# A change to a kernel

A Trainium2 kernel in Tile. Each change is traced through the code before it is run; then its result is given, and at the end why.

## The inputs

From the reference program:

~~~python
D_MODEL = 1024
BATCH = 1
SEQ = 512
DEPTH = 1
GLA_HEADS = 4
GLA_DK = 64
GLA_DV = 128
GLA_LOWRANK = 16
GLA_TAU = 16.0
GLA_CHUNK = 64
MOBA_HEADS = 8
MOBA_DH = 64
MOBA_BLOCK = 256
MOBA_TOPK = 3
MOBA_QCHUNK = 128
REL_BUCKETS = 32
REL_MAX_DIST = 128
MEM_LEN = 256
MEM_HEADS = 4
MEM_DH = 128
N_GROUPS = 4
EXPERTS_PER_GROUP = 8
N_EXPERTS = N_GROUPS * EXPERTS_PER_GROUP
TOPK_IN_GROUP = 2
D_EXPERT = 512
MOE_BLOCK = 128
EPS = 1e-6
GLA_QK = GLA_HEADS * GLA_DK
GLA_V = GLA_HEADS * GLA_DV
MOBA_W = MOBA_HEADS * MOBA_DH
MEM_W = MEM_HEADS * MEM_DH
IN_SPLITS = (GLA_QK, GLA_QK, GLA_V, GLA_V, GLA_LOWRANK, MOBA_W, MOBA_W, MOBA_W, D_MODEL, D_MODEL)
D_IN = sum(IN_SPLITS)
SPLIT_POINTS = tuple(sum(IN_SPLITS[:i + 1]) for i in range(len(IN_SPLITS) - 1))
kernel_name = 'hybrid_gla_moba_hmoe_block'
_drawn_inputs = setup_inputs
def setup_inputs(seed: int = 0) -> dict:
    key = jax.random.key(seed)
    ks = jax.random.split(key, 26)
    f32 = jnp.float32
    L = DEPTH
    def nrm(k, shape, scale):
        return jax.random.normal(k, shape, f32) * scale
    def gain(k, shape):
        return 1.0 + 0.02 * jax.random.normal(k, shape, f32)
    return {
        'x': nrm(ks[0], (BATCH, SEQ, D_MODEL), 1.0),
        'mem': nrm(ks[1], (BATCH, MEM_LEN, D_MODEL), 1.0),
        'g_mem': gain(ks[2], (D_MODEL,)),
        'rel_bias': nrm(ks[3], (REL_BUCKETS, MOBA_HEADS), 0.5),
        'g_mix': gain(ks[4], (L, D_MODEL)),
        'w_in': nrm(ks[5], (L, D_MODEL, D_IN), D_MODEL ** -0.5),
        'w_alpha_up': nrm(ks[6], (L, GLA_LOWRANK, GLA_QK), GLA_LOWRANK ** -0.5),
        'b_alpha': nrm(ks[7], (L, GLA_QK), 0.1),
        'g_gla_head': gain(ks[8], (L, GLA_HEADS, GLA_DV)),
        'w_proj_gla': nrm(ks[9], (L, GLA_V, D_MODEL), GLA_V ** -0.5),
        'w_proj_moba': nrm(ks[10], (L, MOBA_W, D_MODEL), MOBA_W ** -0.5),
        'w_out': nrm(ks[11], (L, D_MODEL, D_MODEL), D_MODEL ** -0.5),
        'g_cross': gain(ks[12], (L, D_MODEL)),
        'w_cq': nrm(ks[13], (L, D_MODEL, MEM_W), D_MODEL ** -0.5),
        'w_ckv': nrm(ks[14], (L, D_MODEL, 2 * MEM_W), D_MODEL ** -0.5),
        'w_co': nrm(ks[15], (L, MEM_W, D_MODEL), MEM_W ** -0.5),
        'g_moe': gain(ks[16], (L, D_MODEL)),
        'w_router_group': nrm(ks[17], (L, D_MODEL, N_GROUPS), D_MODEL ** -0.5),
        'b_router_group': nrm(ks[18], (L, N_GROUPS), 0.01),
        'w_router_expert': nrm(ks[19], (L, D_MODEL, N_EXPERTS), D_MODEL ** -0.5),
        'b_router_expert': nrm(ks[20], (L, N_EXPERTS), 0.01),
        'w_exp_gate': nrm(ks[21], (L, N_EXPERTS, D_MODEL, D_EXPERT), D_MODEL ** -0.5),
        'w_exp_up': nrm(ks[22], (L, N_EXPERTS, D_MODEL, D_EXPERT), D_MODEL ** -0.5),
        'w_exp_down': nrm(ks[23], (L, N_EXPERTS, D_EXPERT, D_MODEL), D_EXPERT ** -0.5),
        'g_final': gain(ks[24], (D_MODEL,)),
    }
def setup_inputs(seed=0):
    import zlib
    import numpy as np
    out = dict(_drawn_inputs(seed))
    spreads = {}
    factors = {'g_mem': 6.391,
     'g_gla_head': 3.826,
     'g_cross': 8.0,
     'b_router_group': 22.688,
     'b_router_expert': 26.8,
     'g_final': 8.145,
     'g_moe': 8.0}
    for name, (base, spread) in spreads.items():
        noise = np.random.default_rng([zlib.crc32(name.encode()), seed]).standard_normal(out[name].shape)
        drawn = base * np.exp(spread * noise) if base else spread * noise
        out[name] = __import__('jax').numpy.asarray(drawn.astype(out[name].dtype))
    for name, factor in factors.items():
        out[name] = (out[name] * factor).astype(out[name].dtype)
    return out
~~~

## The kernel

This version passes the check below. Parts that the changes do not touch are left out, as marked.

~~~python
import math
from contextlib import ExitStack
from itertools import islice
import numpy as np
import concourse.bass as bass
import concourse.tile as tile
from concourse import mybir
from concourse._compat import with_exitstack
F32 = mybir.dt.float32
F32R = mybir.dt.float32r
BF16 = mybir.dt.bfloat16
I32 = mybir.dt.int32
U8 = mybir.dt.uint8
U32 = mybir.dt.uint32
AF = mybir.ActivationFunctionType
ALU = mybir.AluOpType
AX = mybir.AxisListType
P = 128
T = 512
NT = T // P
D = 1024
KD = D // P
NE = 32
CAP = 64
ESTR = 512
NX = (2 * T) // CAP
MASKED = -1.0e30
LOWEST = -3.0e38
EPS = 1e-6
def _t5_buckets():
    n = np.arange(256)
    nf = np.maximum(n, 1).astype(np.float32)
    large = 16 + (np.log(nf / np.float32(16)) / np.float32(math.log(8.0)) * np.float32(16)).astype(np.int32)
    large = np.minimum(large, 31)
    return np.where(n < 16, n, large)
def _shape_constants():
    p = np.arange(P)
    tri = ((p[:, None] <= p[None, :]) & (p[:, None] // 64 == p[None, :] // 64)).astype(np.float32)
    upper = (p[:, None] < p[None, :]).astype(np.float32)
    jcode = np.array([ESTR * e + s for e in range(4) for s in range(CAP)], np.float32)
    e512 = np.arange(NE, dtype=np.float32) * ESTR
    row = np.concatenate([jcode, e512, np.arange(NE, dtype=np.float32), np.arange(NX, dtype=np.float32)])
    keep = np.concatenate(
        [np.eye(P, dtype=np.float32), np.tile(row, (P, 1)), (p % CAP).astype(np.float32)[:, None]], axis=1
    )
    onehot = np.zeros((P, 256), np.float32)
    bucket = _t5_buckets()
    for u in range(256):
        onehot[bucket[255 - u], u] += 1.0
        onehot[31, u] -= 1.0
    early = np.concatenate([tri, upper, onehot], axis=1)
    return np.ascontiguousarray(keep), np.ascontiguousarray(early)
C_KEEP, C_EARLY = _shape_constants()
def bcast_rows(ap, n):
    return bass.AP(tensor=ap.tensor, offset=ap.offset, ap=[[0, P], [1, n]])
@with_exitstack
def block_kernel(ctx, tc, x, mem, g_mem, rel_bias, g_mix, w_in, w_alpha_up, b_alpha, g_gla_head, w_proj_gla,
# ... lines 58 to 61 left out
    V, S, G, PE, SY = nc.vector, nc.scalar, nc.gpsimd, nc.tensor, nc.sync
# ... lines 63 to 66 left out
    cp = ctx.enter_context(tc.tile_pool(name="cp", bufs=1))
    bp = ctx.enter_context(tc.tile_pool(name="bp", bufs=NB))
    mp = ctx.enter_context(tc.tile_pool(name="mp", bufs=MB))
    sp = ctx.enter_context(tc.tile_pool(name="sp", bufs=4))
    pp = ctx.enter_context(tc.tile_pool(name="pp", bufs=8, space=bass.MemoryType.PSUM))
    dp = ctx.enter_context(tc.tile_pool(name="dp", bufs=1, space=bass.MemoryType.DRAM))
    ctx.enter_context(tc.manual_schedule(engines=MANUAL))
    def blk(name, shape, dt=F32):
        return bp.tile([P] + list(shape), dt, tag="b", name=name)
    packed = []
    def med(name, shape, dt=F32, parts=P):
        if packed and name in ("oha", "hid"):
            return packed[0](shape)
        return mp.tile([parts] + list(shape), dt, tag="m", name=name)
    def small(name, shape, dt=F32, bufs=4):
        return sp.tile([P] + list(shape), dt, tag=f"s_{name}", name=name, bufs=bufs)
    def ps(name, shape, parts=P):
        return pp.tile([parts] + list(shape), F32, tag="p", name=name)
    def cut(b):
        at = [0]
        def take(shape, dt=F32):
            size = math.prod(shape) * mybir.dt.size(dt) // 4
            o, at[0] = at[0], at[0] + size
            ap = b[:, o:at[0]]
            if dt != F32:
                ap = ap.bitcast(dt)
            return ap.rearrange("p (a b) -> p a b", b=shape[-1]) if len(shape) > 1 else ap
        return take
    def rows2(name, n, w=T, dt=F32):
        per = 1024 // w
        b = [blk(f"{name}{i}", [per, w], dt) for i in range(-(-n // per))]
        return [b[k // per][:, k % per, :] for k in range(n)]
    def hilo(name, n=KD, w=T):
        return rows2(name + "h", n, w, F32R), rows2(name + "l", n, w, F32R)
    def f(ap):
        return ap.bitcast(F32)
    def mm3(o, lh, ll, rh, rl, first, last):
        PE.matmul(o, lh, rh, start=first, stop=False)
        PE.matmul(o, lh, rl, start=False, stop=False)
        PE.matmul(o, ll, rh, start=False, stop=last)
    def mm(o, l, r, first=True, last=True, **kw):
        PE.matmul(o, l, r, start=first, stop=last, **kw)
    def tcol(t):
        return slice(t * P, (t + 1) * P)
    marks = set()
    def weave(main, fill):
        for req in main:
            if isinstance(req, str):
                while req not in marks:
                    next(fill)
            else:
                while req > 0:
                    step = next(fill, None)
                    if step is None:
                        break
                    req -= step
    def drain(*gens):
        for g in gens:
            for _ in g:
                pass
    def chain(*gens):
        for g in gens:
            yield from g
    plan, loaded, ready, used = [], [], [], [0]
    def wview(w):
        return w.rearrange("(k p) n -> p k n", p=P)
    def add_feat(w, c0, nt):
        for i in range(nt):
            plan.append((wview(w)[:, :, c0 + i * P:c0 + (i + 1) * P], KD, P))
    def add_rows(w, c0, n, kparts=(4, 4)):
        kk = 0
        for kn in kparts:
            plan.append((wview(w)[:, kk:kk + kn, c0:c0 + n], kn, n))
            kk += kn
# ... lines 141 to 164 left out
    def split(hi, lo, src, eng=V):
        S.activation(hi, src, AF.Copy)
        eng.tensor_tensor(lo, src, f(hi), op=ALU.subtract)
    def wload(n):
        while len(loaded) < min(n, len(plan)):
            src, k, w = plan[len(loaded)]
            raw = blk("wraw", [k, w])
            SY.dma_start(raw, src)
            loaded.append(raw)
    def wsplit(n, eng=V):
        wload(n)
        while len(ready) < min(n, len(plan)):
            _, k, w = plan[len(ready)]
            hi, lo = blk("whi", [k, w], F32R), blk("wlo", [k, w], F32R)
            split(hi, lo, loaded[len(ready)], eng)
            ready.append((hi, lo))
    def wnext(k, n):
        i = used[0]
        assert plan[i][1:] == (k, n), (i, plan[i][1:], k, n)
        used[0] += 1
        wload(i + 1 + AHEAD)
        wsplit(i + 1 + SAHEAD)
        return ready[i]
    keep = cp.tile([P, C_KEEP.shape[1]], F32, name="keep")
    x_in = [blk(f"xi{t}", [D]) for t in range(NT)]
    g_row = bp.tile([1, D], F32, tag="b", name="g_row")
    SY.dma_start(g_row, g_mix)
    for c in range(2):
        SY.dma_start(x_in[0][:, 512 * c:512 * c + 512], x[0:P, 512 * c:512 * c + 512])
    SY.dma_start(keep[:, 0:P], c_keep[:, 0:P])
    wload(1)
    SY.dma_start(x_in[1], x[P:2 * P, :])
    wload(5)
    for t in range(2, NT):
        SY.dma_start(x_in[t], x[t * P:(t + 1) * P, :])
    SY.dma_start(keep[:, P:], c_keep[:, P:])
    ident = keep[:, 0:128]
    jc = keep[:, 128:384]
    e512 = keep[:, 384:416]
    e32 = keep[:, 416:448]
    ix = keep[:, 448:448 + NX]
    pslot = keep[:, 448 + NX:449 + NX]
    first, route = cut(blk("first", [D])), cut(blk("route", [D]))
    early = first([512])
    SY.dma_start(early, c_early)
    tri = early[:, 0:128]
    wup = first([256])[0:17, :]
    SY.dma_start(wup[0:16, :], w_alpha_up)
    SY.dma_start(wup[16:17, :], b_alpha.rearrange("(a d) -> a d", a=1))
    relb = first([8])[0:32, :]
    SY.dma_start(relb, rel_bias)
    neghalf = cp.tile([P, 4], F32, name="neghalf")
    ones_b = cp.tile([P, P], BF16, name="ones_b")
    V.memset(ones_b, 1.0)
    V.memset(neghalf, -0.5)
    ones_r = med("ones_r", [P])
    V.memset(ones_r, 1.0)
    upper = route([P], BF16)
    e4 = route([NE], BF16)
    gmask = first([4, P], U8)
    def keep_warm(n):
        o = ps("warm", [P])
        for _ in range(n):
            mm(o, ones_b, ones_b)
    S.activation(small("warm", [1]), neghalf[:, 0:1], AF.Silu)
    keep_warm(WARM[0])
# ... lines 231 to 236 left out
    def rms_scale(rows, eng=S):
        junk = blk("junk", [D])
        ss = small("ss", [1])
        ms = small("ms", [1])
        if eng is V:
            V.tensor_tensor_reduce(out=junk, in0=rows, in1=rows, scale=1.0 / D, scalar=EPS, op0=ALU.mult, op1=ALU.add,
                                   accum_out=ms)
        else:
            S.activation(junk, rows, AF.Square, accum_out=ss)
            V.tensor_scalar(ms, ss, 1.0 / D, EPS, op0=ALU.mult, op1=ALU.add)
        r = small("rr", [1])
        G.tensor_tensor(r, ms, neghalf[:, 0:1], op=ALU.pow)
        return r
    def norm_rows(rows, gain):
        return scaled_rows(rows, rms_scale(rows), gain)
    def scaled_rows(rows, r, gain):
        xr = blk("xr", [D])
        V.scalar_tensor_tensor(xr, rows, r, gain, op0=ALU.mult, op1=ALU.mult)
        return xr
    class Feat:
        def __init__(self, name, n=KD, w=T):
            self.per = 1024 // w
            self.hb = [blk(f"{name}h{i}", [self.per, w], F32R) for i in range(n // self.per)]
            self.lb = [blk(f"{name}l{i}", [self.per, w], F32R) for i in range(n // self.per)]
            self.hi = [self.hb[k // self.per][:, k % self.per, :] for k in range(n)]
            self.lo = [self.lb[k // self.per][:, k % self.per, :] for k in range(n)]
        def put(self, k0, cols, src):
            parts = [((k0 + j) // self.per, src[:, j:j + self.per, :]) for j in range(0, src.shape[1], self.per)]
            for b, part in parts:
                S.activation(self.hb[b][:, :, cols], part, AF.Copy)
            for b, part in parts:
                V.tensor_tensor(self.lb[b][:, :, cols], part, f(self.hb[b][:, :, cols]), op=ALU.subtract)
    def to_feat(xr, dst, t, between=lambda: None):
        for h in range(2):
            if h:
                between()
            t_ps = ps("tps", [4, P])
            for j in range(4):
                PE.transpose(t_ps[:, j, :], xr[:, (4 * h + j) * P:(4 * h + j + 1) * P], ident)
            dst.put(4 * h, tcol(t), t_ps)
    def feat(o, wh, wl, xh, xl, us=0.65):
        nk = len(xh)
        for k in range(nk):
            mm3(o, wh[:, k, :], wl[:, k, :], xh[k], xl[k], k == 0, k == nk - 1)
            yield us
    def in_feat(n, evac, src, mark=None, w=T):
        for i in range(n):
            wh, wl = wnext(KD, P)
            o = ps("fo", [w])
            yield from feat(o, wh, wl, src.hi, src.lo, 0.65 * w / T)
            evac(i, o)
        marks.add(mark)
# ... lines 289 to 305 left out
    junk = blk("junk", [2, 512])
    S.activation(junk[:, 0], x_in[0][:, 0:512], AF.Square, scale=1.0 / math.sqrt(D), accum_out=ssq[:, 0:1])
    V.tensor_tensor_reduce(out=junk[:, 1], in0=x_in[0][:, 512:], in1=x_in[0][:, 512:], scale=1.0 / D, scalar=EPS,
                           op0=ALU.mult, op1=ALU.add, accum_out=ssq[:, 1:2])
# ... lines 310 to 359 left out
    tbd = dp.tile([8, P, 384], F32, name="tbd")
    tbias = []
    def load_bias():
        SY.dma_start(tbd, tb.rearrange("h (a u) -> h a u", a=1).to_broadcast([8, P, 384]))
        tbias.extend(rows2("tbias", 8, 256))
        tap = tbd[:, :, :]
        for h in range(8):
            SY.dma_start(tbias[h], bass.AP(tensor=tap.tensor, offset=tap.offset + 127 + P * 384 * h,
                                           ap=[[383, P], [1, 256]]))
# ... lines 369 to 387 left out
    def queries(i, o):
        rows = rows2(f"qm{i}", 2, dt=F32R)
        for a, own in enumerate(halves):
            S.activation(rows[a][own], o[own], AF.Copy, scale=0.125)
        for a, own in enumerate(halves):
            V.scalar_tensor_tensor(rows[a][halves[1 - a]], o[own], 0.125, f(rows[a][own]), op0=ALU.mult,
                                   op1=ALU.subtract)
            qmT.append(rows[a])
    def project():
        yield from in_feat(2, lambda i, o: S.activation(qk[2 + i], o, AF.Copy), hT)
        yield from in_feat(2, lambda i, o: S.activation(qk[i], o, AF.Copy, scale=0.125), hT, mark="qk")
        for j in range(2):
            yield from in_rows(256, lambda t, o: S.activation(vg[t][:, 256 * j:256 * j + 256], o, AF.Copy), hT)
        marks.add("v")
        yield from in_feat(4, keys, hT)
        yield from in_feat(4, queries, hT)
        vm.extend(rows2("vm", NT))
        for j in range(2):
            yield from in_rows(256, lambda t, o: S.activation(vm[t][:, 256 * j:256 * j + 256], o, AF.Copy), hT)
    gla_out = []
    def gla():
        at_ps = ps("at_ps", [T], parts=16)
        for t in range(NT):
            PE.transpose(at_ps[:, tcol(t)], alr[:, t, :], ident)
        alrT = med("alrT", [T], parts=17)
        G.memset(alrT, 1.0)
        V.tensor_copy(alrT[0:16, :], at_ps)
        ghb = med("ghb", [512])
        SY.dma_start(ghb, bcast_rows(g_gla_head, 512))
        yield 2.0
        loga = blk("loga", [NT, 256])
        zz, ab = [], []
        for i in range(2):
# ... lines 421 to 423 left out
            zz.append(z_ps.rearrange("p a b -> p (a b)"))
            ab.append(med("tmp", [512]))
            S.activation(ab[i], zz[i], AF.Abs)
        for i in range(2):
# ... lines 428 to 435 left out
        yield "qk"
        q3, k4s, decs, st = [None] * 2, [None] * 2, [None] * 2, [None] * 2
        def c3(ap):
            return ap.rearrange("p (c t) -> p c t", t=64)
        for hp in range(2):
# ... lines 441 to 443 left out
            b_sb, dm, q1, k2 = rows2(f"gw{hp}", 4)
            q3[hp] = med("q3", [512])
            k4s[hp] = k4 = med("k4", [512])
            S.activation(b_sb, b_ps, AF.Copy, scale=1.0 / 16.0)
            bv = c3(b_sb)
            V.tensor_tensor(c3(dm), bv, bv[:, :, 31:32].to_broadcast([P, 8, 64]), op=ALU.subtract)
            S.activation(q1, dm, AF.Exp)
            S.activation(k2, dm, AF.Exp, scale=-1.0)
            V.tensor_tensor(q1, qk[hp], q1, op=ALU.mult)
            V.tensor_tensor(k2, qk[2 + hp], k2, op=ALU.mult)
            V.tensor_tensor(c3(dm), bv[:, :, 63:64].to_broadcast([P, 8, 64]), bv, op=ALU.subtract)
            S.activation(k4, dm, AF.Exp)
            V.tensor_tensor(k4, qk[2 + hp], k4, op=ALU.mult)
            decs[hp] = dec = small("dec", [8], bufs=2)
            S.activation(dec, bv[:, :, 63], AF.Exp)
            S.activation(q3[hp], b_sb, AF.Exp)
            V.tensor_tensor(q3[hp], qk[hp], q3[hp], op=ALU.mult)
            yield 6.0
            for half in range(2):
                sl = slice(64 * half, 64 * half + 64)
                a_ps = ps("a_ps", [NT, P])
                for t in range(NT):
                    mm(a_ps[:, t, :], k2[sl, tcol(t)], q1[sl, tcol(t)])
# ... lines 467 to 469 left out
            for t in range(NT):
                PE.transpose(kr_ps[:, t, :], k4[:, tcol(t)], ident)
            kr = med("kr", [NT, P])
            V.tensor_copy(kr, kr_ps)
            yield GF[hp]
# ... lines 475 to 483 left out
            for c in range(7):
                kv = kv_ps[c % 2][:, c // 2, :]
                if c == 0:
                    V.tensor_copy(st[hp][:, 1, :], kv)
                else:
                    V.scalar_tensor_tensor(st[hp][:, c + 1, :], st[hp][:, c, :], dec[:, c:c + 1], kv, op0=ALU.mult,
                                           op1=ALU.add)
            yield 2.0
        for t in range(NT):
            G.tensor_tensor(rg[t], rg[t], ghb, op=ALU.mult)
        def finish(t, ot):
            t_ps = ps("ogt", [4, P])
            for h in range(4):
                PE.transpose(t_ps[:, h, :], ot[:, h, :], ident)
            og.put(0, tcol(t), t_ps)
# ... lines 499 to 501 left out
        for t in range(NT):
            o_ps = [ps(f"o_ps{half}", [2, P]) for half in range(2)]
            sq = med("tmp", [4, P])
            for half in range(2):
                sl = slice(64 * half, 64 * half + 64)
# ... lines 507 to 520 left out
            G.tensor_tensor(rr, ss, neghalf, op=ALU.pow)
            ot = med("ot", [4, P])
            for h in range(4):
                V.scalar_tensor_tensor(ot[:, h, :], o_ps[h % 2][:, h // 2, :], rr[:, h:h + 1], rg[t][:, tcol(h)],
# ... lines 525 to 538 left out
    def gates():
        for z in (zg, zm):
            z.extend(rows2("z", 8))
            yield from in_feat(8, lambda i, o: S.activation(z[i], o, AF.Copy), hT)
    def moba():
        def scores(hp, i):
            L = (i + 1) * P
# ... lines 546 to 569 left out
        def normalise(i, res):
            for pr, sm in res:
                if i > 1:
                    V.tensor_tensor(sm[:, 0:1], sm[:, 0:1], sm[:, 1:2], op=ALU.add)
                ri = small("ri", [1])
                V.reciprocal(ri, sm[:, 0:1])
                V.tensor_scalar(pr[:, 0:(i + 1) * P], pr[:, 0:(i + 1) * P], ri, None, op0=ALU.mult)
        def transposed(i, res):
            pts = []
            for pr, _ in res:
                t_ps = ps("ptp", [i + 1, P])
                for j in range(i + 1):
                    PE.transpose(t_ps[:, j, :], pr[:, tcol(j)], ident)
                pt = med("pt", [i + 1, P])
                S.activation(pt, t_ps, AF.Copy)
                pts.append(pt)
            return pts
        def values(hp, i, pts, o_ps):
            for j in range(i + 1):
                for half in range(2):
                    h = 2 * hp + half
                    sl = slice(64 * half, 64 * half + 64)
                    mm(o_ps[sl, tcol(i)], vm[j][:, h * 64:(h + 1) * 64], pts[half][:, j, :], j == 0, j == i,
                       skip_group_check=True)
        items = [(hp, i) for hp in range(4) for i in range(NT)]
        prev, o_ps = None, {}
        def finish(hp, i, pts):
            if i == 0:
                o_ps[hp] = ps("mo_ps", [T])
            values(hp, i, pts, o_ps[hp])
            if i == NT - 1:
                split(om.hi[hp], om.lo[hp], o_ps[hp])
        for hp, i in items:
# ... lines 603 to 650 left out
        def part(o, t, ks):
            for k in ks:
                mm3(o, mT.hi[k][:, tcol(t)], mT.lo[k][:, tcol(t)], wos[k // 2][0][:, k % 2, :],
                    wos[k // 2][1][:, k % 2, :], k == 0, k == KD - 1)
# ... lines 655 to 696 left out
    gcol = cp.tile([P, KD], F32, name="gcol")
    V.tensor_copy(gcol, gps)
    V.tensor_tensor(wr, wr, gcol.rearrange("p (k a) -> p k a", a=1).to_broadcast([P, KD, 40]), op=ALU.mult)
    SC = 1.0 / math.sqrt(128.0)
# ... lines 701 to 705 left out
    def c_scores(t):
        sc_c[t] = [ps("cs_ps", [2, 256]) for hh in range(2)]
        for h in range(4):
            mm(sc_c[t][h // 2][:, h % 2, :], qc[h][:, tcol(t)], kc[:, h, :])
    def c_exp(t):
        pr_c[t] = []
        for s_ps in sc_c.pop(t):
            nm = small("nm2", [2])
            V.tensor_reduce(nm, s_ps, axis=AX.X, op=ALU.max)
            V.tensor_scalar(nm, nm, -SC, None, op0=ALU.mult)
            pr = med("prc", [2, 256])
            sm = small("sm2", [2])
            for a in range(2):
                S.activation(pr[:, a, :], s_ps[:, a, :], AF.Exp, bias=nm[:, a:a + 1], scale=SC,
                             accum_out=sm[:, a:a + 1])
            pr_c[t].append((pr, sm))
    def c_normalise(t):
        for pr, sm in pr_c[t]:
            ri = small("ri2", [2])
            V.reciprocal(ri, sm)
            for a in range(2):
                V.tensor_scalar(pr[:, a, :], pr[:, a, :], ri[:, a:a + 1], None, op0=ALU.mult)
    def c_transpose(t):
        pt_c[t] = ptc = blk("ptc", [4, 2, P])
        for hh, (pr, _) in enumerate(pr_c.pop(t)):
            t_ps = ps("ptc_ps", [4, P])
            for a in range(2):
                for j in range(2):
                    PE.transpose(t_ps[:, 2 * a + j, :], pr[:, a, tcol(j)], ident)
            S.activation(ptc[:, 2 * hh:2 * hh + 2].rearrange("p a j q -> p (a j) q"), t_ps, AF.Copy)
    def c_values(t):
        ptc = pt_c.pop(t)
        o_ps = ps("co_ps", [4, P])
        for h in range(4):
            for j in range(2):
                mm(o_ps[:, h, :], vc[:, j, tcol(h)], ptc[:, h, j, :], j == 0, j == 1)
        oc[t] = med("och", [4, P], F32R), med("ocl", [4, P], F32R)
        split(*oc[t], o_ps)
    def c_out(t, c):
# ... lines 745 to 756 left out
    def c_residual(t, c):
        xs = x_sb[t][:, 512 * c:512 * c + 512]
        V.tensor_tensor(xs, x2o.pop((t, c)), xs, op=ALU.add)
        junk = med("sqj", [512])
        S.activation(junk, xs, AF.Square, scale=1.0 / math.sqrt(D), accum_out=ssq[t][:, c:c + 1])
    def c_feat(t, h):
        t_ps = ps("hx_ps", [4, P])
        for j in range(4):
            PE.transpose(t_ps[:, j, :], x_sb[t][:, (4 * h + j) * P:(4 * h + j + 1) * P], ident)
        S.activation(hx[t][:, 4 * h:4 * h + 4, :], t_ps, AF.Copy)
    def c_logits(t):
        l_ps = ps("l_ps", [40])
        for k in range(KD):
            mm(l_ps, hx[t][:, k, :], wr[:, k, :], k == 0, k == KD - 1)
        V.scalar_tensor_tensor(lg[:, t, :], l_ps, r2[t], rbias, op0=ALU.mult, op1=ALU.add)
    def c_scale(t):
        ms = small("ms", [1])
        V.scalar_tensor_tensor(ms, ssq[t][:, 0:1], EPS, ssq[t][:, 1:2], op0=ALU.add, op1=ALU.add)
        r2[t] = small("rr", [1])
        G.tensor_tensor(r2[t], ms, neghalf[:, 0:1], op=ALU.pow)
    def c_high(t):
        S.activation(xrh[t], x_sb[t], AF.Copy, scale=r2[t])
    def c_low(t, cs=(0, 1)):
        for c in cs:
            h = slice(512 * c, 512 * c + 512)
            V.scalar_tensor_tensor(xrl[t][:, h], x_sb[t][:, h], r2[t], f(xrh[t][:, h]), op0=ALU.mult, op1=ALU.subtract)
    def load_gate_up(e):
        for q in range(4):
            for w in (w_exp_gate, w_exp_up):
                b = blk("we", [2, 512])
                SY.dma_start(b, wexp(w, e, 2 * q, 2 * q + 2))
                yield b
    def load_down(e):
        for q in range(4):
            b = blk("we", [D])
            SY.dma_start(b.rearrange("p (k n) -> p k n", k=1), wexp(w_exp_down, e, q, q + 1))
            yield b
# ... lines 794 to 796 left out
    def eload(n):
        while eloads[0] < min(n, 12 * NE):
            e = eloads[0] // 12
            blocks[e].append(next(experts[e]))
            eloads[0] += 1
    def wexp(w, e, k0, k1):
        if isinstance(e, int):
            return w[0][e].rearrange("(k p) n -> p k n", p=P)[:, k0:k1, :]
        return w[0][e].rearrange("a (k p) n -> p (a k) n", p=P)[:, k0:k1, :]
    def rt(name, shape, dt=F32):
        return cp.tile([P] + list(shape), dt, name="rt_" + name)
    def bc(ap, shape):
        return ap.to_broadcast([P] + shape)
    gl = lg[:, :, 0:4]
    top = [route([NT, 8]) for i in range(3)]
    gm, m1, m2 = (m[:, :, 0:1] for m in top)
    OH = [route([NT, NE]) for i in range(2)]
    OHb = rt("OHb", [NT, NE], BF16)
    code = rt("code", [NT, 2])
    def first_max(i, vals, t):
        V.max(top[i][:, t, :], vals)
        at = small("at", [8], U32, bufs=2)
        V.max_index(at, top[i][:, t, :], vals)
        pos = small("pos", [1], bufs=2)
        V.tensor_copy(pos, at[:, 0:1])
        return pos
    def c_route(t):
        g = first_max(0, lg[:, t, 0:8], t)
        pen = small("pen", [4, 1], bufs=2)
        V.tensor_scalar(pen[:, :, 0], e32[:, 0:4], g, MASKED, op0=ALU.not_equal, op1=ALU.mult)
        el = small("el", [NE], bufs=1)
        V.tensor_tensor(el.rearrange("p (g j) -> p g j", g=4), lg[:, t, 8:40].rearrange("p (g j) -> p g j", g=4),
                        bc(pen, [4, 8]), op=ALU.add)
        V.tensor_scalar(OH[0][:, t, :], e32, first_max(1, el, t), None, op0=ALU.is_equal)
        el2 = small("el2", [NE], bufs=1)
        V.scalar_tensor_tensor(el2, OH[0][:, t, :], MASKED, el, op0=ALU.mult, op1=ALU.add)
        V.tensor_scalar(OH[1][:, t, :], e32, first_max(2, el2, t), None, op0=ALU.is_equal)
        V.tensor_tensor(OHb[:, t, :], OH[0][:, t, :], OH[1][:, t, :], op=ALU.add)
    def c_code(t):
        rk_ps = ps("rk_ps", [NE])
        mm(rk_ps, ones_b, e4, True, False)
        for s in range(t):
            mm(rk_ps, ones_b, OHb[:, s, :], False, False)
        mm(rk_ps, upper, OHb[:, t, :], False, True)
        for i in range(2):
            junk = small("rkj", [NE], bufs=1)
            V.tensor_tensor_reduce(out=junk, in0=rk_ps, in1=OH[i][:, t, :], scale=1.0, scalar=0.0, op0=ALU.mult,
                                   op1=ALU.add, accum_out=code[:, t, i:i + 1])
    def tile_hots(oh, rel, t, ns, a=None):
        a = med("oha", [ns]) if a is None else a
        V.tensor_scalar(a, jc[:, 0:ns], rel[:, t, 0:1], None, op0=ALU.is_equal)
        V.scalar_tensor_tensor(oh[:, t, :], jc[:, 0:ns], rel[:, t, 1:2], a, op0=ALU.is_equal, op1=ALU.add)
    def c_gather_part(t, kk, q):
        for a in range(2):
            mm(g0[kk][:, a, :], (xrh, xrl)[q][t][:, tcol(2 * kk + a)], oh[:, t, :], t == 0 and a == 0 and q == 0,
               t == NT - 1 and q == 1, skip_group_check=True)
    def c_gather(t, kks=range(KD // 2)):
        for kk in kks:
            if t == 0:
                g0[kk] = ps("g_ps", [2, 4 * CAP])
            for q in range(2):
                if not (t == NT - 1 and q == 0):
                    c_gather_part(t, kk, q)
            if t == NT - 1:
                k = 2 * kk
                S.activation(xT[k], g0[kk][:, 0, :], AF.Copy, scale=gcol[:, k:k + 1])
                V.tensor_scalar(xT[k + 1], g0[kk][:, 1, :], gcol[:, k + 1:k + 2], None, op0=ALU.mult)
    ge, gs, ex, den = (route([NT, n]) for n in (4, 1, 1, 1))
    wts = rt("wts", [NT, 2])
    sid = rt("sid", [NE])
    cw = []
    def c_weights():
        V.tensor_tensor(ge, gl, bc(gm, [NT, 4]), op=ALU.subtract)
        V.tensor_tensor(ex, m2, m1, op=ALU.subtract)
        S.activation(ge, ge, AF.Exp)
        S.activation(ex, ex, AF.Exp)
        V.tensor_reduce(gs, ge, axis=AX.X, op=ALU.add)
        V.scalar_tensor_tensor(den, ex, 1.0, gs, op0=ALU.add, op1=ALU.mult)
        V.reciprocal(wts[:, :, 0:1], den)
        V.tensor_tensor(wts[:, :, 1:2], wts[:, :, 0:1], ex, op=ALU.mult)
        V.tensor_scalar(sid, e512, pslot, None, op0=ALU.add)
    def c_bcast():
        cw.extend(blk(f"cw{q}", [2, T]) for q in range(2))
        for q, src in enumerate((code, wts)):
            for i in range(2):
                b_ps = ps("cb_ps", [T])
                for t in range(NT):
                    PE.transpose(b_ps[:, tcol(t)], bc(src[:, t, i:i + 1], [P]), ident)
                S.activation(cw[q][:, i, :], b_ps, AF.Copy)
                yield
    g0, oh = {}, blk("oh", [NT, 4 * CAP], F32R)
    xT = rows2("xT", KD, 4 * CAP)
    vgen = chain(*(in_rows(256, lambda t, o, j=j: S.activation(vc[:, t, 256 * j:256 * j + 256], o, AF.Copy), mn, nt=2)
                   for j in range(2)))
# ... lines 891 to 898 left out
    drain(vgen)
    wco.extend(wnext(2, 512) for _ in range(2))
    eload(PRE[0])
    c_transpose(0)
    c_scores(2)
    c_transpose(1)
    c_values(0)
    wco.extend(wnext(2, 512) for _ in range(2))
    c_scores(3)
    c_exp(2)
    for t in range(NT):
        c_out(t, 0)
        if t:
            c_route(t - 1)
        else:
            c_normalise(2)
        c_residual(t, 0)
        c_out(t, 1)
        c_residual(t, 1)
        if t + 1 < NT:
            c_values(t + 1)
        else:
            eload(PRE[2])
            c_gather(0, [2, 3])
# ... lines 923 to 925 left out
        if t:
            c_code(t - 1)
            tile_hots(oh, code, t - 1, 4 * CAP)
        if t == NT - 1:
            c_gather(1, LATE[0])
# ... lines 931 to 948 left out
    c_code(NT - 1)
    tile_hots(oh, code, NT - 1, 4 * CAP)
    c_low(NT - 1)
    for kk in range(KD // 2):
# ... lines 953 to 957 left out
    def spill_list():
        ct_ps = ps("ct_ps", [NE])
        for t in range(NT):
            mm(ct_ps, ones_b, OHb[:, t, :], t == 0, t == NT - 1)
        extra = rt("extra", [NE])
        V.tensor_scalar(extra, ct_ps, float(CAP), None, op0=ALU.is_gt)
        for j in range(2, T // CAP):
            V.scalar_tensor_tensor(extra, ct_ps, float(CAP * j), extra, op0=ALU.is_gt, op1=ALU.add)
        yield
        cum = [rt(f"cum{i}", [NE]) for i in range(2)]
# ... lines 968 to 973 left out
        yield
        le = med("le", [NX, NE])
        cum_b = bc(cum.rearrange("p (a n) -> p a n", a=1), [NX, NE])
        V.tensor_tensor(le, cum_b, bc(ix.rearrange("p (x a) -> p x a", a=1), [NX, NE]), op=ALU.is_le)
        xe = rt("xe", [NX])
        V.tensor_reduce(xe, le, axis=AX.X, op=ALU.add)
        yield
        V.tensor_tensor(le, cum_b, le, op=ALU.mult)
        xb = rt("xb", [NX])
        V.tensor_reduce(xb, le, axis=AX.X, op=ALU.max)
        yield
        V.tensor_tensor(xb, ix, xb, op=ALU.subtract)
        V.tensor_scalar(xb, xb, 1.0, float(CAP), op0=ALU.add, op1=ALU.mult)
        V.scalar_tensor_tensor(xb, xe, float(ESTR), xb, op0=ALU.mult, op1=ALU.add)
        xi = rt("xi", [1 + NX], I32)
        V.tensor_copy(xi[:, 0:1], cum[:, NE - 1:NE])
        V.tensor_scalar(xi[:, 1:1 + NX], xe, float(NE - 1), None, op0=ALU.min)
        spilled.extend((xi, xb))
    def group_hots(g):
        rel = small("rel", [NT, 2], bufs=2)
        V.tensor_scalar(rel, code, -float(4 * ESTR * g), None, op0=ALU.add)
        oh = blk("oh", [NT, 4 * CAP], F32R)
        for t in range(NT):
            tile_hots(oh, rel, t, 4 * CAP)
        return oh
    def gather(oh, xT, ns):
        for k in range(KD):
            o = ps("g_ps", [ns])
            for t in range(NT):
                for q, src in enumerate((xrh, xrl)):
                    mm(o, src[t][:, tcol(k)], oh[:, t, :], t == 0 and q == 0, t == NT - 1 and q == 1)
            S.activation(xT[k], o, AF.Copy, scale=gcol[:, k:k + 1])
            yield
    def slot_rows(codes):
        ot = med("ot", [T], F32R)
        oa = med("oa", [T])
        V.tensor_scalar(oa, cw[0][:, 0, :], codes, None, op0=ALU.is_equal)
        V.scalar_tensor_tensor(ot, cw[0][:, 1, :], codes, oa, op0=ALU.is_equal, op1=ALU.add)
        ws = small("ws", [2])
        for i in range(2):
            V.scalar_tensor_tensor(oa, cw[0][:, i, :], codes, cw[1][:, i, :], op0=ALU.is_equal, op1=ALU.mult,
                                   accum_out=ws[:, i:i + 1])
        V.tensor_tensor(ws[:, 0:1], ws[:, 0:1], ws[:, 1:2], op=ALU.add)
        return ot, ws
    def gate_up(g_ps, k, xk, w):
        for c in range(2):
            for q in range(2):
                mm(g_ps[64 * c:64 * c + 64, q, :], xk, w[2 * (k // 2) + q][:, k % 2, 256 * c:256 * c + 256],
                   k == 0 and q == 0, k == KD - 1, skip_group_check=True)
    def hidden(g_ps, ws):
        hid = med("hid", [4, P])
        row = hid[:, 0:2, :].rearrange("p a b -> p (a b)")
        S.activation(row, g_ps[:, 0, :], AF.Silu)
        V.scalar_tensor_tensor(row, row, ws[:, 0:1], g_ps[:, 1, :], op0=ALU.mult, op1=ALU.mult)
        return hid
    def hidden_t(hid):
        t_ps = ps("ht_ps", [2, P])
        for a in range(2):
            PE.transpose(t_ps[:, a, :], hid[:, a, :], ident)
        S.activation(hid[:, 2:4, :], t_ps, AF.Copy)
        return hid[:, 2:4, :]
    def down(hid_t, w):
        y_ps = [ps("y_ps", [512]) for c in range(2)]
        for ft in range(4):
            for c in range(2):
                mm(y_ps[c][64 * c:64 * c + 64], hid_t[:, ft % 2, 64 * (ft // 2):64 * (ft // 2) + 64],
                   w[8 + ft][:, 512 * c:512 * c + 512], ft == 0, ft == 3, skip_group_check=True)
        ys = [med("ys", [512], F32R) for c in range(2)]
        for c in range(2):
            ho, lo = slice(64 * c, 64 * c + 64), slice(64 - 64 * c, 128 - 64 * c)
            S.activation(ys[c][ho], y_ps[c][ho], AF.Copy)
            V.tensor_tensor(ys[c][lo], y_ps[c][ho], f(ys[c][ho]), op=ALU.subtract)
        return ys
    def combine(ot, ys):
        for t in range(NT):
            for c in range(2):
                o = ps("c_ps", [512])
                mm(o, ot[:, tcol(t)], ys[c])
                xs = x_sb[t][:, 512 * c:512 * c + 512]
                V.tensor_tensor(xs, o, xs, op=ALU.add)
                yield t, c
    def overflow(xi, xb):
        n_extra = nc.values_load(xi[0:1, 0:1], min_val=0, max_val=NX - 1,
                                 skip_runtime_bounds_check_because="2 T assignments fill fewer than NX whole blocks")
        with tc.For_i(0, n_extra, 1, iteration_sync='staggered') as i:
            e = nc.sync.value_load(xi[0:1, bass.ds(i + 1, 1)], min_val=0, max_val=NE - 1)
            packed.append(cut(blk("loop", [D])))
            w = list(load_gate_up(bass.ds(e, 1)))
            base = small("base", [1], bufs=1)
            V.tensor_copy(base, xb[:, bass.ds(i, 1)])
            rel = small("relx", [NT, 2], bufs=1)
            V.tensor_scalar(rel, code, base, None, op0=ALU.subtract)
            codes = small("codes", [1], bufs=1)
            V.tensor_tensor(codes, pslot, base, op=ALU.add)
            oh, part, xT = blk("oh", [NT, CAP], F32R), med("oha", [CAP]), rows2("xT", KD, CAP)
            for t in range(NT):
                tile_hots(oh, rel, t, CAP, part)
            drain(gather(oh, xT, CAP))
            ot, ws = slot_rows(codes)
            g_ps = ps("gu_ps", [2, 256])
            for k in range(KD):
                gate_up(g_ps, k, xT[k], w)
# ... lines 1076 to 1078 left out
    def steps(g, n):
        for _ in range(n):
            next(g, None)
    acc = {}
    def x_half(t, c):
        return x_sb[t][:, 512 * c:512 * c + 512]
    def preload(parts):
        for t, c in parts:
            acc[t, c] = ps("c_ps", [512])
            mm(acc[t, c], ident, x_half(t, c), True, False)
    bcast, slot, spill = c_bcast(), None, spill_list()
    comb, gat = iter(()), iter(())
    xT_next, oh_next = None, None
    for e in range(NE):
        w = blocks[e]
        if e == SPILL_AT:
            drain(comb)
            eload(12 * e + PRE[4])
            overflow(*spilled)
        eload(12 * e + 12 + PRE[3 if e < 4 else 5][e % 4])
        if e % 4 == 0 and e:
            xT = xT_next
        g_ps = ps("gu_ps", [2, 256])
        s0 = (e % 4) * CAP
        for k in range(KD):
            gate_up(g_ps, k, xT[k][:, s0:s0 + CAP], w)
            if e == 0 and k >= BC_AT:
                next(bcast, None)
                if k == BC_AT + 3:
                    slot = slot_rows(sid[:, 0:1])
            if e == NE - 1:
                steps(comb, LAST_COMB[k])
            elif k >= KD - COMB[e % 4][0]:
                next(comb, None)
        if e % 4 == GAT_AT and e + 4 - GAT_AT < NE:
            xT_next = rows2("xT", KD, 4 * CAP)
            gat = gather(oh_next, xT_next, 4 * CAP)
        hid = hidden(g_ps, slot[1])
        last = iter(PRELOAD if e == NE - 1 else ())
        if e == NE - 1:
            drain(comb)
        steps(comb, COMB[e % 4][1])
        preload(islice(last, LAST_PRE[0]))
        steps(gat, GATS[e % 4][0])
        hid_t = hidden_t(hid)
        drain(comb)
        preload(islice(last, LAST_PRE[1]))
        steps(gat, GATS[e % 4][1])
        ot = slot[0]
# ... lines 1128 to 1139 left out
    def last_product(t, c):
        o = acc.get((t, c)) or ps("c_ps", [512])
        mm(o, ot[:, tcol(t)], ys[c], (t, c) not in acc)
        x3[t, c] = o
    def last_sum(t, c):
        if (t, c) not in acc:
            xs = x_half(t, c)
            V.tensor_tensor(xs, x3[t, c], xs, op=ALU.add)
            x3[t, c] = xs
    def square(t, c):
        S.activation(blk("sqj", [512]), x3[t, c], AF.Square, scale=1.0 / math.sqrt(D), accum_out=ssq[t][:, c:c + 1])
    def scale(t):
        ms = small("ms", [1])
        V.scalar_tensor_tensor(ms, ssq[t][:, 0:1], EPS, ssq[t][:, 1:2], op0=ALU.add, op1=ALU.add)
        r = small("rr", [1])
        G.tensor_tensor(r, ms, neghalf[:, 0:1], op=ALU.pow)
        return r
    def finish(t, c, r):
        gain = gf[:, 512 * c:512 * c + 512]
        o = xg.get((t, c))
        if o:
            S.activation(o, o, AF.Copy, scale=r)
        else:
            o = blk("xo", [512])
            V.scalar_tensor_tensor(o, x3[t, c], r, gain, op0=ALU.mult, op1=ALU.mult)
        SY.dma_start(out[tcol(t), 512 * c:512 * c + 512], o)
# ... lines 1166 to 1188 left out
    r[2] = scale(2)
    finish(1, 0, r[1])
    r[3] = scale(3)
    finish(1, 1, r[1])
    for t in (2, 3):
        for c in range(2):
            finish(t, c, r[t])
OH_AT, GAT_AT, GATS = 1, 2, ((0, 0), (0, 0), (2, 2), (2, 2))
COMB = ((3, 3), (3, 3), (5, 2), (5, 2))
LAST_COMB, LAST_PRE = (0, 0, 1, 2, 2, 2, 1, 0), (1, 1)
PRELOAD = (0, 0), (0, 1), (1, 0), (1, 1)
ON_POOL = ()
MEM_AT, WOS = (0, 1), {5: 4, 6: 4}
LATE = [], [], range(4)
BC_AT = 2
GF = (2.0, 8.0)
KDUP = "SV"
NB = 48
WARM = (14, 12)
SPILL_AT = 28
AHEAD, SAHEAD = 4, 2
FILL = (4, 3), (5, 3), (5, 4), (5, 4)
MANUAL = None
PRE = (8, 16, 16, (21, 19, 17, 15), 12, (15, 15, 15, 13))
MB = 5
_INS = ['x', 'mem', 'g_mem', 'rel_bias', 'g_mix', 'w_in', 'w_alpha_up', 'b_alpha', 'g_gla_head', 'w_proj_gla',
        'w_proj_moba', 'w_out', 'g_cross', 'w_cq', 'w_ckv', 'w_co', 'g_moe', 'w_router_group', 'b_router_group',
        'w_router_expert', 'b_router_expert', 'w_exp_gate', 'w_exp_up', 'w_exp_down', 'g_final']
_OUTS = [((1, 512, 1024), 'float32')]
def kernel(**inputs):
    import concourse.bacc as _bacc
    import concourse.tile as _tile
    from concourse.bass_utils import run_bass_kernel_spmd as _run
    nc = _bacc.Bacc("TRN2", target_bir_lowering=False, num_devices=1)
    arrays, args = {}, []
    named = [(name, np.ascontiguousarray(inputs[name])) for name in _INS]
    for name, a in named + [("c_keep", C_KEEP), ("c_early", C_EARLY)]:
        arrays[f"in_{name}_dram"] = a
        args.append(nc.dram_tensor(f"in_{name}_dram", a.shape, mybir.dt.from_np(a.dtype), kind="ExternalInput").ap())
    for i, (shape, dtype) in enumerate(_OUTS):
        dt = mybir.dt.from_np(np.dtype(dtype))
        args.append(nc.dram_tensor(f"out_{i}_dram", shape, dt, kind="ExternalOutput").ap())
    with _tile.TileContext(nc) as tc:
# ... lines 1232 to 1235 left out
~~~

## The check

Each version is built for the chip and then run in the instruction-level simulator with its race detector on. The run must end, and the outputs must be finite and agree with the reference within bounds. A version can fail by a data race, a semaphore race, a deadlock, NaN or inf, wrong values, a read of memory that it has not written, or a refusal by the build. The simulator fills memory that was never written with NaN and refuses most reads of bytes that still belong to an earlier tile. Tile gives a tile its slot at its first write; tiles of one tag take their slots in the order in which the code first writes them, while other ready work may be reordered; a deadlock over slots is found when the kernel is built.

## Change 1, to the kernel above

~~~diff
--- before.py
+++ after.py
@@ -9,6 +9,7 @@
 F32 = mybir.dt.float32
 F32R = mybir.dt.float32r
 BF16 = mybir.dt.bfloat16
+I16 = mybir.dt.int16
 I32 = mybir.dt.int32
 U8 = mybir.dt.uint8
 U32 = mybir.dt.uint32
@@ -37,7 +38,7 @@
     p = np.arange(P)
     tri = ((p[:, None] <= p[None, :]) & (p[:, None] // 64 == p[None, :] // 64)).astype(np.float32)
     upper = (p[:, None] < p[None, :]).astype(np.float32)
-    jcode = np.array([ESTR * e + s for e in range(4) for s in range(CAP)], np.float32)
+    jcode = np.array([ESTR * e + s for e in range(4) for s in range(CAP)], np.int16).view(np.float32)
     e512 = np.arange(NE, dtype=np.float32) * ESTR
     row = np.concatenate([jcode, e512, np.arange(NE, dtype=np.float32), np.arange(NX, dtype=np.float32)])
     keep = np.concatenate(
@@ -78,8 +79,9 @@
         if packed and name in ("oha", "hid"):
             return packed[0](shape)
         return mp.tile([parts] + list(shape), dt, tag="m", name=name)
-    def small(name, shape, dt=F32, bufs=4):
-        return sp.tile([P] + list(shape), dt, tag=f"s_{name}", name=name, bufs=bufs)
+    def small(name, shape, dt=F32):
+        few = math.prod(shape) <= 8
+        return sp.tile([P] + list(shape), dt, tag="few" if few else f"s_{name}", name=name, bufs=NS if few else 1)
     def ps(name, shape, parts=P):
         return pp.tile([parts] + list(shape), F32, tag="p", name=name)
     def cut(b):
@@ -199,11 +201,11 @@
         SY.dma_start(x_in[t], x[t * P:(t + 1) * P, :])
     SY.dma_start(keep[:, P:], c_keep[:, P:])
     ident = keep[:, 0:128]
-    jc = keep[:, 128:384]
-    e512 = keep[:, 384:416]
-    e32 = keep[:, 416:448]
-    ix = keep[:, 448:448 + NX]
-    pslot = keep[:, 448 + NX:449 + NX]
+    jc = keep[:, 128:256].bitcast(I16)
+    e512 = keep[:, 256:288]
+    e32 = keep[:, 288:320]
+    ix = keep[:, 320:320 + NX]
+    pslot = keep[:, 320 + NX:321 + NX]
     first, route = cut(blk("first", [D])), cut(blk("route", [D]))
     early = first([512])
     SY.dma_start(early, c_early)
@@ -214,8 +216,9 @@
     relb = first([8])[0:32, :]
     SY.dma_start(relb, rel_bias)
     neghalf = cp.tile([P, 4], F32, name="neghalf")
-    ones_b = cp.tile([P, P], BF16, name="ones_b")
-    V.memset(ones_b, 1.0)
+    ones_c = cp.tile([P, 1], BF16, name="ones_c")
+    V.memset(ones_c, 1.0)
+    ones_b = ones_c.to_broadcast([P, P])
     V.memset(neghalf, -0.5)
     ones_r = med("ones_r", [P])
     V.memset(ones_r, 1.0)
@@ -454,7 +457,7 @@
             V.tensor_tensor(c3(dm), bv[:, :, 63:64].to_broadcast([P, 8, 64]), bv, op=ALU.subtract)
             S.activation(k4, dm, AF.Exp)
             V.tensor_tensor(k4, qk[2 + hp], k4, op=ALU.mult)
-            decs[hp] = dec = small("dec", [8], bufs=2)
+            decs[hp] = dec = small("dec", [8])
             S.activation(dec, bv[:, :, 63], AF.Exp)
             S.activation(q3[hp], b_sb, AF.Exp)
             V.tensor_tensor(q3[hp], qk[hp], q3[hp], op=ALU.mult)
@@ -815,20 +818,20 @@
     code = rt("code", [NT, 2])
     def first_max(i, vals, t):
         V.max(top[i][:, t, :], vals)
-        at = small("at", [8], U32, bufs=2)
+        at = small("at", [8], U32)
         V.max_index(at, top[i][:, t, :], vals)
-        pos = small("pos", [1], bufs=2)
+        pos = small("pos", [1])
         V.tensor_copy(pos, at[:, 0:1])
         return pos
     def c_route(t):
         g = first_max(0, lg[:, t, 0:8], t)
-        pen = small("pen", [4, 1], bufs=2)
+        pen = small("pen", [4, 1])
         V.tensor_scalar(pen[:, :, 0], e32[:, 0:4], g, MASKED, op0=ALU.not_equal, op1=ALU.mult)
-        el = small("el", [NE], bufs=1)
+        el = small("el", [NE])
         V.tensor_tensor(el.rearrange("p (g j) -> p g j", g=4), lg[:, t, 8:40].rearrange("p (g j) -> p g j", g=4),
                         bc(pen, [4, 8]), op=ALU.add)
         V.tensor_scalar(OH[0][:, t, :], e32, first_max(1, el, t), None, op0=ALU.is_equal)
-        el2 = small("el2", [NE], bufs=1)
+        el2 = small("el2", [NE])
         V.scalar_tensor_tensor(el2, OH[0][:, t, :], MASKED, el, op0=ALU.mult, op1=ALU.add)
         V.tensor_scalar(OH[1][:, t, :], e32, first_max(2, el2, t), None, op0=ALU.is_equal)
         V.tensor_tensor(OHb[:, t, :], OH[0][:, t, :], OH[1][:, t, :], op=ALU.add)
@@ -839,7 +842,7 @@
             mm(rk_ps, ones_b, OHb[:, s, :], False, False)
         mm(rk_ps, upper, OHb[:, t, :], False, True)
         for i in range(2):
-            junk = small("rkj", [NE], bufs=1)
+            junk = small("rkj", [NE])
             V.tensor_tensor_reduce(out=junk, in0=rk_ps, in1=OH[i][:, t, :], scale=1.0, scalar=0.0, op0=ALU.mult,
                                    op1=ALU.add, accum_out=code[:, t, i:i + 1])
     def tile_hots(oh, rel, t, ns, a=None):
@@ -876,7 +879,7 @@
         V.tensor_tensor(wts[:, :, 1:2], wts[:, :, 0:1], ex, op=ALU.mult)
         V.tensor_scalar(sid, e512, pslot, None, op0=ALU.add)
     def c_bcast():
-        cw.extend(blk(f"cw{q}", [2, T]) for q in range(2))
+        cw.extend((med("codes", [2, T], I16), blk("wts", [2, T])))
         for q, src in enumerate((code, wts)):
             for i in range(2):
                 b_ps = ps("cb_ps", [T])
@@ -990,7 +993,7 @@
         V.tensor_scalar(xi[:, 1:1 + NX], xe, float(NE - 1), None, op0=ALU.min)
         spilled.extend((xi, xb))
     def group_hots(g):
-        rel = small("rel", [NT, 2], bufs=2)
+        rel = small("rel", [NT, 2])
         V.tensor_scalar(rel, code, -float(4 * ESTR * g), None, op0=ALU.add)
         oh = blk("oh", [NT, 4 * CAP], F32R)
         for t in range(NT):
@@ -1006,7 +1009,7 @@
             yield
     def slot_rows(codes):
         ot = med("ot", [T], F32R)
-        oa = med("oa", [T])
+        oa = ps("oa", [T])
         V.tensor_scalar(oa, cw[0][:, 0, :], codes, None, op0=ALU.is_equal)
         V.scalar_tensor_tensor(ot, cw[0][:, 1, :], codes, oa, op0=ALU.is_equal, op1=ALU.add)
         ws = small("ws", [2])
@@ -1059,11 +1062,11 @@
             e = nc.sync.value_load(xi[0:1, bass.ds(i + 1, 1)], min_val=0, max_val=NE - 1)
             packed.append(cut(blk("loop", [D])))
             w = list(load_gate_up(bass.ds(e, 1)))
-            base = small("base", [1], bufs=1)
+            base = small("base", [1])
             V.tensor_copy(base, xb[:, bass.ds(i, 1)])
-            rel = small("relx", [NT, 2], bufs=1)
+            rel = small("relx", [NT, 2])
             V.tensor_scalar(rel, code, base, None, op0=ALU.subtract)
-            codes = small("codes", [1], bufs=1)
+            codes = small("codes", [1])
             V.tensor_tensor(codes, pslot, base, op=ALU.add)
             oh, part, xT = blk("oh", [NT, CAP], F32R), med("oha", [CAP]), rows2("xT", KD, CAP)
             for t in range(NT):
@@ -1195,7 +1198,7 @@
             finish(t, c, r[t])
 OH_AT, GAT_AT, GATS = 1, 2, ((0, 0), (0, 0), (2, 2), (2, 2))
 COMB = ((3, 3), (3, 3), (5, 2), (5, 2))
-LAST_COMB, LAST_PRE = (0, 0, 1, 2, 2, 2, 1, 0), (1, 1)
+LAST_COMB, LAST_PRE = (0, 0, 2, 2, 2, 2, 0, 0), (1, 1)
 PRELOAD = (0, 0), (0, 1), (1, 0), (1, 1)
 ON_POOL = ()
 MEM_AT, WOS = (0, 1), {5: 4, 6: 4}
@@ -1210,7 +1213,8 @@
 FILL = (4, 3), (5, 3), (5, 4), (5, 4)
 MANUAL = None
 PRE = (8, 16, 16, (21, 19, 17, 15), 12, (15, 15, 15, 13))
-MB = 5
+MB = 6
+NS = 24
 _INS = ['x', 'mem', 'g_mem', 'rel_bias', 'g_mix', 'w_in', 'w_alpha_up', 'b_alpha', 'g_gla_head', 'w_proj_gla',
         'w_proj_moba', 'w_out', 'g_cross', 'w_cq', 'w_ckv', 'w_co', 'g_moe', 'w_router_group', 'b_router_group',
         'w_router_expert', 'b_router_expert', 'w_exp_gate', 'w_exp_up', 'w_exp_down', 'g_final']
~~~

### Trace

1. The hunks in order.
- `I16` is added as a dtype name.
- `jcode` becomes 256 int16 values viewed as 128 fp32 words. `keep` loses 128 columns and its slices move.
- `small` puts every tile of at most 8 elements on one tag `few` with NS=24 slots. Larger ones get a tag each with one slot. The `bufs=` arguments go.
- `ones_b` becomes a zero-step broadcast of a [P,1] BF16 tile.
- `cw[0]` becomes an int16 tile on tag `m`; `cw[1]` stays on `b`.
- `oa` in `slot_rows` moves from tag `m` to PSUM tag `p`.
- `LAST_COMB` is reshaped, and MB goes from 5 to 6.

2. The constant. The row now holds 128 + 32 + 32 + 16 = 208 columns, and `keep` has 128 + 208 + 1 = 337. The slices are jc 128:256, e512 256:288, e32 288:320, ix 320:336 and pslot 336:337. These match the concatenation, with NX = 1024/64 = 16. The largest jcode is 512·3+63 = 1599, which fits int16. As an fp32 word the high half is at most 0x063F, so no word is a NaN or infinity; concatenate and tile keep the bits. `SY.dma_start(keep[:, P:], c_keep[:, P:])` is fp32 to fp32, so no cast touches the subnormal words.

3. Does reading `jc` as int16 give the right numbers? `keep[:, 128:256].bitcast(I16)` yields 256 elements in the order of the numpy view. `tile_hots` uses `jc[:, 0:ns]` with ns 256 or 64. For ns=64 the values are 0..63, as before. The Trainium skill's page "VectorE: DVE Perf Modes" states that compute is fp32 inside, with integers converted exactly below 2^24. The fp32 scalar `rel` therefore compares exactly. Negative or large `rel` values match nothing, as intended. The output `a` and the F32R `oh` keep their dtypes.

4. Is the zero-step `ones_b` legal and initialised? `V.memset(ones_c, 1.0)` precedes `keep_warm`, and the AP refers to the same tile, so dependency tracking sees it. `.to_broadcast` directly on a tile also appears in `bc(pen, [4, 8])`. As a stationary operand, column step 0 lies within the range −1023 to 1024 that the TensorE page gives for fast weight load; dim 0 still steps one partition. As the moving operand it reads 128 equal columns. In `c_code`, `mm(rk_ps, ones_b, OHb[:, s, :], False, False)` has K=128, M=128, N=32, unchanged. The sums stay the same.

5. Can int16 hold the codes? A code is 512·e plus a rank: at most 31·512 + 511 = 16383, below 32767. The values are integers, so the ScalarE write `S.activation(cw[q][:, i, :], b_ps, AF.Copy)` is exact for q=0. That destination is SBUF, so the four-byte PSUM write rule does not apply. Weights go to `cw[1]`, still F32. In the overflow loop `codes = pslot + base` is fp32 and compares with the converted int16, also exactly.

6. Is `cw` written before it is read? At e=0 `next(bcast)` runs for k=2,3,4,5. The first call creates both tiles and fills q=0,i=0; the fourth fills q=1,i=1. `slot_rows(sid[:, 0:1])` follows the fourth call at k = BC_AT+3 = 5. All four rows are written by then.

7. `oa` in PSUM. [P,512] F32 is 2048 bytes, one bank. The write `V.tensor_scalar(oa, ...)` is four-byte. `V.scalar_tensor_tensor(ot, cw[0][:, 1, :], codes, oa, ...)` has one PSUM tensor input, which is the limit; `codes` is a pointer scalar in SBUF. The two later operations only write `oa` and read SBUF, with `ws` in SBUF. No GpSimd or DMA access touches it. VectorE is the sole engine on that bank while the tile lives, so no conflict of banks arises within it, and handover between tiles is ordered by Tile.

8. Can the extra bank starve tag `p`, which has 8? At e=0 the holders are `g_ps`, one `cb_ps` in flight and `oa`; the earlier `g0` banks are freed by their scaled copies into `xT`. The three uses of `oa` need only `cw`, `codes` and a slot for `ot`. Its release therefore does not hang on a later matmul. In the overflow loop `gather` has been drained before `slot_rows`, and `g_ps` is created after it. At the last expert `acc` can hold four banks, plus two `y_ps`. Whether a `slot_rows` call falls there is in the lines left out after `ot = slot[0]`; one more bank still gives 7.

9. Tag `m`. `cw[0]` is [2,512] int16 = 2048 bytes, equal to a [512] F32 slot. It keeps one slot until the last `slot_rows`, so five of MB=6 remain, the former count. `oa` has also left the tag, so demand falls. Typical holders are two `ot`, `hid`, two `ys` and a passing `oha` or `le`; the same set fitted in five with `oa` besides. In the loop `oha` and `hid` come from `packed`.

10. Tag `few`. Could live tiles reach 24 and stop? Around the cross phase: four `rr` in `r2`, possibly four `ssq`, at most four `nm2` and four `sm2` under the old limit, a couple of `ri2`, and `at`, `pos`, `pen`. That is about 20 to 22 even at a generous count, and `nm2` dies after its exponentials. In the expert phase there are `ws` for two experts, `rel`, and possibly `ssq`. In the loop `base`, `relx`, `codes` and `ws` add four. Earlier, `dec` takes two and the gla and moba statistics a handful. Tiles are taken from a free pool, so a long-lived one does not block the others. The lines left out in moba and gla may hold more; a count over 24 does not follow from the printed ones.

11. Mixed dtypes on `few`: the largest tiles are 8 elements of four bytes, and U32 `at` fits. `el`, `el2` and `rkj` keep one slot each.

12. Space. Blocks take 48·4096 = 196608 and `m` 6·2048 = 12288, together 208896. About 212992 is usable, leaving 4096 bytes. The printed `cp` tiles at 32-byte granularity: `keep` 1376, OHb 256, sid, extra and two `cum` 512, and nine small ones about 350: roughly 2500. `sp`: 24·32 + 3·128 = 1152. That gives about 3650, leaving about 450 for unseen `cp` tiles. Against the old version, `m` grows by 2048, `keep` falls by 512, `ones_b` by 224, and `sp` by at least 1056 from the visible tags, more with moba's unseen ones. The net growth is at most about 250 bytes and may be nil. A refusal is possible but not shown.

13. `LAST_COMB`: both tuples sum to 8, which are the eight yields of `combine` (4 tiles × 2 halves). `drain(comb)` still precedes `preload`, so `x_half` is final when the identity matmul reads it. Two consecutive `c_ps` banks per step are freed by VectorE adds independent of `g_ps`.

14. Weighing. No printed line gives a wrong value, an unwritten read or an illegal operand. The riskiest new access is the int16 code row, closed by the bound of 16383 and by the fourth `next(bcast)` at k=5. The residual doubts are the tight SBUF total and the unseen holders of `few`. The forecast is that the version passes.

Verdict before the run: it passes the check (chance of passing: 81 in 100).

### Result

The version passed the check.

## Why change 1 passed

A near version deadlocked:

~~~text
DeadlockException: Deadlock detected!
Tile hid_5113 (needed by I-5114, InstActivation from kernel.py::1027) is waiting for a slot of tag 'm' of pool 'mp' (bufs=5); all of that tag's slots are held by codes_4966, ot_5004, ot_5027, ys_5045, ys_5046.
If the tiles on a line above must be live at the same time, raise bufs= for their tag or give some of them another tag.
  line 1232, in kernel: with _tile.TileContext(nc) as tc:
~~~

From that version to this one (the hunks that bear on the fault; 9 others are left out):

~~~diff
--- before.py
+++ after.py
@@ -1212,5 +1214,6 @@
 MANUAL = None
 PRE = (8, 16, 16, (21, 19, 17, 15), 12, (15, 15, 15, 13))
-MB = 5
+MB = 6
+NS = 24
 _INS = ['x', 'mem', 'g_mem', 'rel_bias', 'g_mix', 'w_in', 'w_alpha_up', 'b_alpha', 'g_gla_head', 'w_proj_gla',
         'w_proj_moba', 'w_out', 'g_cross', 'w_cq', 'w_ckv', 'w_co', 'g_moe', 'w_router_group', 'b_router_group',
~~~

The weak place is tag `m` around `hid`. `med("codes", [2, T], I16)` occupies one `m` slot from `c_bcast` to the last `slot_rows`. When `hidden` writes `hid`, the near version's message shows the rest: the slots of `bufs=5` are held by `codes_4966`, `ot_5004`, `ot_5027`, `ys_5045`, `ys_5046`, and `hid_5113` gets none.

The old `ot` and the `ys` pair are last read in the final two products of `combine`. The code writes `hid` first: with `COMB` (3, 3), six of its eight yields come before `hidden_t`, and two are left to `drain(comb)` after it. Those last `c_ps` tiles follow `ht_ps` in tag `p`, and `ht_ps` needs `hid`. That ordering likely closes the cycle; the message names only the holders.

`MB = 6` gives six slots for the five holders plus `hid`. In the earlier kernel `MB = 5` was enough because `cw[0]` lay on tag `b`, leaving two `ot`, two `ys` and `hid`.

The deciding rule is slot allocation at first write, as the code and the message show. The near version produced no program. The pass is a simulator result; the chip was not run.

The trace in hindsight. The forecast was right. Step 9 decided it: `codes` takes one slot and five remain.

Step 9 is false in "the same set fitted in five with `oa` besides": two `ot`, two `ys` and `hid` already make five, so a simultaneous `oa` would be a sixth.

Step 12 is false in "`sp` by at least 1056 from the visible tags": the printed calls had 49 small slots, 1568 bytes, against 24·32 = 768, a fall of 800. The net growth from printed tags is then 2048 − 512 − 224 − 800 = 512 bytes, not 250. Its "nine small ones about 350" is also miscounted: eight small `cp` tiles are printed, 384 bytes, which leaves the rough total of 2500 standing.

Step 8 omits a need in "need only `cw`, `codes` and a slot for `ot`": the last two uses of `oa` also write `ws`, a tile of `few`.

Step 10 estimated holders of `few`, and steps 8 and 12 met left-out lines. The pass settles, for this build, that 24 slots, the PSUM banks and the SBUF total suffice.

To carry over. When a long-lived tile moves onto a rotating tag, count the tiles live at the tag's next first write, including those whose last reads need the tile written there, directly or through the order of another tag, and check that `bufs` covers that tile too.
